# A change to a kernel

A Trainium2 kernel in raw Bass. Each change is traced through the code before it is run; then its result is given, and at the end why.

## The inputs

From the reference program:

~~~python
D_MODEL = 1024
BATCH = 1
SEQ = 256
DEPTH = 1
HEAD_DIM = 64
N_HEADS_FOX = 8
N_HEADS_MOBA = 8
FOX_WIDTH = N_HEADS_FOX * HEAD_DIM
MOBA_WIDTH = N_HEADS_MOBA * HEAD_DIM
MIX_WIDTH = FOX_WIDTH + MOBA_WIDTH
IN_WIDTH = 3 * FOX_WIDTH + 3 * MOBA_WIDTH + N_HEADS_FOX
Q_BLOCK = 128
MOBA_BLOCK = 256
MOBA_TOPK = 3
MOBA_Q_CHUNK = 64
NUM_BUCKETS = 32
MAX_DISTANCE = 128
N_EXPERTS = 32
TOP_K = 4
D_EXPERT = D_MODEL
SWIGLU_LIMIT = 7.0
SWIGLU_ALPHA = 1.702
EXPERT_ROW_BLOCK = 128
RMS_EPS = 1e-6
D_FF = 2816
F_GROUPS = 4
F_GROUP_CH = 128
F_WIDTH = F_GROUPS * F_GROUP_CH
DA_HEADS = 4
DA_HEAD_DIM = 64
DA_V_DIM = 2 * DA_HEAD_DIM
QK_WIDTH = DA_HEADS * 2 * DA_HEAD_DIM
V_WIDTH = DA_HEADS * DA_V_DIM
GATE_WIDTH = 2 * D_MODEL
IN_WIDTH_2 = F_WIDTH + 2 * QK_WIDTH + V_WIDTH + GATE_WIDTH
REL_BUCKETS = 32
REL_MAX_DIST = 128
NORM_EPS = 1e-6
SUBLN_EPS = 1e-5
_drawn_inputs = setup_inputs
def setup_inputs(seed=0):
    out = dict(first_inputs(seed))
    for name, value in second_inputs(seed + 1).items():
        if name != "x":
            out[name + "_2"] = value
    return out
def setup_inputs(seed=0):
    import zlib
    import numpy as np
    out = dict(_drawn_inputs(seed))
    spreads = {}
    factors = {'g_post_ffn': 3.39,
     'b_router': 2.841,
     'b_gate_up': 8.0,
     'b_down': 8.0,
     'ffn1_norm_2': 6.884,
     'mix_norm_2': 4.402,
     'lambda_q2_2': 37.52,
     'lambda_k2_2': 200.0,
     'subln_g_2': 179.325,
     'ffn2_norm_2': 29.562,
     'final_norm_2': 22.516,
     'rel_bias_2': 7.101,
     'lambda_k1_2': 4.118}
    for name, (base, spread) in spreads.items():
        noise = np.random.default_rng([zlib.crc32(name.encode()), seed]).standard_normal(out[name].shape)
        drawn = base * np.exp(spread * noise) if base else spread * noise
        out[name] = jnp.asarray(drawn.astype(out[name].dtype))
    for name, factor in factors.items():
        out[name] = (out[name] * factor).astype(out[name].dtype)
    return out
~~~

## The kernel

This version passes the check below. Parts that the changes do not touch are left out, as marked.

~~~python
import math
from contextlib import ExitStack
import concourse.bass as bass
import numpy as np
from concourse import mybir
F32 = mybir.dt.float32
F32R = mybir.dt.float32r
I32 = mybir.dt.int32
U32 = mybir.dt.uint32
ALU = mybir.AluOpType
ACT = mybir.ActivationFunctionType
AX = mybir.AxisListType.X
# ... lines 13 to 72 left out
def two_blocks(nc, a, const1, const2, out):
    with ExitStack() as ctx:
# ... lines 75 to 351 left out
        mv = mark()
        PIECESV = len(pieces)
# ... lines 354 to 358 left out
        HALF_GATES = mv[0] + KT
# ... lines 360 to 417 left out
        def last_piece(u):
            return next(n for n in (PIECES0, wo1_done, PIECESV, PIECES1, len(pieces)) if u["pieces"][-1] < n) - 1
# ... lines 420 to 600 left out
        def _(act):
# ... lines 602 to 616 left out
            def split_until(p):
                while split[0] <= p:
                    q = split[0]
                    if q in (0, 2):
                        act.wait_ge(sem("win_half" if q else "win_quarter"), 16)
                    elif q == 4 or pieces[q][0] != pieces[q - 1][0]:
                        slab_wait(act, pieces[q][0])
                    if q >= 4:
                        act.wait_ge(sem("piece_mm"), q - 3)
                    w, high, _ = piece_views(q)
                    f(high, w).then_inc(sem("split_high"), 1)
                    split[0] += 1
# ... lines 629 to 634 left out
            def copy_units(u0, u1):
                waiting = None
                for u in units[u0:u1]:
                    split_until(min(u["pieces"][-1] + 3, last_piece(u)))
                    if u["op"] in SUMMED:
                        act.wait_ge(*u["ready"])
                        f(second_of(u), PS[:, u["i"] % 4, T:2 * T]).then_inc(sem("unit_second"), 1)
                        if waiting is not None:
                            finish(waiting)
                        waiting = u
                        continue
                    if waiting is not None:
                        finish(waiting)
                        waiting = None
                    if u["eng"] != "A":
                        continue
                    src = PS[:, u["i"] % 4, 0:(T if u["kind"] == "T" else HALF)]
                    act.wait_ge(*u["ready"])
                    if u["op"] == "scale":
                        ins = nc.scalar.mul(u["dst"], src, DH ** -0.5)
                    else:
                        ins = f(u["dst"], src)
                    ins.then_inc(sem("unit_A"), 1)
                if waiting is not None:
                    finish(waiting)
            def norm(k, scale, bias):
                for tt in range(TT):
                    if k > 2 and tt and scale is not None:
                        split_until(split[0])
# ... lines 664 to 685 left out
            def norm_columns(k, scale, bias):
                if k >= 2:
                    split_until(split[0])
# ... lines 689 to 719 left out
            def post_norms_and_norm(scale, bias):
# ... lines 721 to 728 left out
                split_until(split[0])
# ... lines 730 to 733 left out
            split_until(1)
# ... lines 735 to 739 left out
            copy_units(m0[0], m0[0] + 6)
# ... lines 741 to 743 left out
            copy_units(m0[0] + 6, FORGET)
# ... lines 745 to 748 left out
            copy_units(FORGET, m1[0])
# ... lines 750 to 754 left out
            for p in range(NHEAD // 2 + 1):
# ... lines 756 to 778 left out
                if p in split_at:
                    split_until(PIECES0 + split_at[p])
            split_until(PIECES0 + 5)
# ... lines 782 to 784 left out
            split_until(wo1_done - 1)
            load_root()
            post_norm_and_norm(AB[:, 24:32], AB[:, 16:24])
            act.wait_ge(sem("router_part_mm"), 1)
            f(RPART, PS[:, 4, 0:T]).then_inc(sem("router_part"), 1)
            act.wait_ge(sem("router_max"), 1)
            for tt in range(TT):
                f(RT[:, tt, 16:20], RT[:, tt, 0:4], ACT.Exp, bias=RT[:, tt, 24:25],
                  accum_out=RT[:, tt, 25:26])
                f(RT[:, tt, 32:64], LG[:, tt, :], ACT.Exp, bias=RT[:, tt, 24:25]).then_inc(sem("router_exp"), 1)
            for h in range(2):
                act.wait_ge(sem("htok_mm"), 3 + h)
                f(XN[:, 1, h * HALF:(h + 1) * HALF], PS[:, 2 + h, :]).then_inc(sem("token_rows"), 1)
            act.wait_ge(sem("gates_mm"), 1)
            f(GTT, PS[:, 6, 0:T]).then_inc(sem("gates_sb"), 1)
            for s in ("sig", "sgt_sb", "y_A"):
                act.sem_inc(sem(s), 1)
            act.wait_ge(sem("counted"), 1)
            def gate(n, c):
                act.wait_ge(sem("gate_min"), n)
                act.wait_ge(sem("gated"), n - 1)
                f(SIG, GC, ACT.Sigmoid, scale=1.702).then_inc(sem("sig"), 1)
            def selections(b):
                def body(n, c):
                    act.wait_ge(sem("sgt_mm"), n)
                    f(SGT[b][c % INL], PS[:, ROW_BANK[c % INL], 0:T]).then_inc(sem("sgt_sb"), 1)
                return body
            def result(banks):
                def body(n, c):
                    act.wait_ge(sem("expert_down_mm"), n)
                    f(YS[c % INL], PS[:, banks[c % INL], :]).then_inc(sem("y_A"), 1)
                return body
            with act.Fori(0, NE // ACT_TURN) as i:
                for q in range(ACT_TURN):
                    e = i * ACT_TURN + q
                    n = load_count(act, e)
                    chunks(act, n, e, gate, [sem("sig")])
                    if q == 0:
                        chunks(act, n, e, result(EARLY_DOWN_BANK), [sem("y_A")])
                    chunks(act, n, e, selections(q % 2), [sem("sgt_sb")])
                    if q:
                        chunks(act, n, e, result(DOWN_BANK), [sem("y_A")])
            with crowded(act):
                to_spare(act, ("sig", "sgt_sb", "y_A"))
                with act.Fori(0, NE) as e:
                    for c in range(INL, NCH):
                        gate(spare(e, c), c)
                        selections(0)(spare(e, c), c)
                        result(DOWN_BANK)(spare(e, c), c)
                act.wait_ge(sem("combined"), spare(NE - 1, NCH - 1))
            load_root()
            act.wait_ge(sem("combined"), done(NE))
            post_norms_and_norm(VC[:, R_F1:R_F1 + 8], None)
            copy_units(m1[0], m2[0])
            split_until(down_done[0] - 1)
            load_root()
            norm(3, VC[:, R_MN:R_MN + 8], None)
            copy_units(m2[0], mv[0])
            act.wait_ge(sem("lam_dots"), 1)
            f(ST[0:1, 76:78], ST[0:1, 74:76], ACT.Exp).then_inc(sem("lam_exp"), 1)
            for g in range(4):
                if g:
                    split_until(PIECESV + g - 1)
                act.wait_ge(sem("four_mm"), g + 1)
                f(YT[:, g, :], PS[:, 6 + g % 2, 0:T]).then_inc(sem("four_sb"), 1)
            for t in range(8 + 2):
                if 2 <= t < 10:
                    s = t - 2
                    act.wait_ge(sem("diff_turned"), s + 1)
                    if s >= 2:
                        act.wait_ge(sem("diff_mixed"), s - 1)
                    f(PT2[:, s % 2, :], PS[:, 6 + s % 2, 0:T]).then_inc(sem("diff_turned_sb"), 1)
                if t < 8:
                    b = t % 3
                    act.wait_ge(sem("diff_max"), t + 1)
                    if t >= 3:
                        act.wait_ge(sem("diff_turned"), t - 2)
                    if t == 0:
                        act.wait_ge(sem("four_sb"), 4)
                        act.wait_ge(sem("four_mm"), 4)
                    for c in range(2):
                        ins = f(PD[b][:, c, :], PS[:, DIFF_BANKS[t % 2][c], 0:T], ACT.Exp,
# ... lines 867 to 872 stand in the diff
                f(area(11264 + s * P, P), PS[:, 4 + s // 4, (s % 4) * P:(s % 4 + 1) * P], ACT.Square,
                  accum_out=ST[:, 40 + s:41 + s]).then_inc(sem("sub_sums"), 1)
            act.wait_ge(sem("sub_scales"), 1)
            f(ST[:, 56:64], ST[:, 48:56], ACT.Sqrt).then_inc(sem("sub_sums"), 1)
            f(YTH, YT).then_inc(sem("fourier_high"), 1)
            copy_units(mv[0], HALF_GATES)
            act.wait_ge(sem("sub_turned"), 2)
            f(OTH[:, 2:4, :], PS[:, 7, :].rearrange("p (h t) -> p h t", h=2), scale=ST[:, 73:74]).then_inc(sem("sub_sb"), 1)
            copy_units(HALF_GATES, m3[0])
            for j in range(KT):
                split_until(branch_pieces[j] + 4)
                act.wait_ge(sem("merged"), j + 1)
                f(MH[:, j, :], MSUM[j % 2]).then_inc(sem("merged_high"), 1)
            split_until(wo_done - 1)
            load_root()
            norm(4, VC[:, R_F2:R_F2 + 8], None)
            copy_units(m3[0], m4[0])
            split_until(len(pieces) - 1)
            load_root()
            norm(5, None, None)
        @block.tensor
        def _(pe):
            mm = nc.tensor.matmul
            def three(out_, lhs, rhs, first, last, **kw):
                mm(out_, lhs[0], rhs[0], start=first, stop=False, **kw)
                mm(out_, lhs[0], rhs[1], start=False, stop=False, **kw)
                return mm(out_, lhs[1], rhs[0], start=False, stop=last, **kw)
            def pair(bank, high, low, k, first, last):
                mm(PS[:, bank, :].rearrange("p (a t) -> p a t", a=2), high, HT_PAIR[:, :, k, :], start=first, stop=False,
                   skip_group_check=True)
                return mm(PS[:, bank, 0:T], low, HT_PAIR[:, 0, k, :], start=False, stop=last, skip_group_check=True)
            def keep_on(n, bank):
                for _ in range(n):
                    mm(PS[:, bank, HALF - P:HALF], ident, ident, start=True, stop=True, skip_group_check=True)
            def tok_rows(p, tt, parts, kt0, bank, first, last):
                _, high, low = piece_views(p)
                t0 = slice(tt * P, (tt + 1) * P)
                for k in range(2):
                    ins = three(PS[:, bank, :], [x[:, kt0 + k, t0] for x in parts], (high[:, k, :], low[:, k, :]),
                                first and k == 0, last and k == 1, skip_group_check=True)
                return ins
            def tok_piece(p, parts, kt0, bank_of, first, last):
                pe.wait_ge(sem("split_low"), p + 1)
                for tt in range(TT):
                    ins = tok_rows(p, tt, parts, kt0, bank_of(tt), first, last)
                ins.then_inc(sem("piece_mm"), 1)
            def sum_rows(todo, parts, last_kt, ready=None):
                for p, kt0, h in todo[:-4]:
                    if ready is not None:
                        pe.wait_ge(sem(ready), kt0 + 2)
                    tok_piece(p, parts, kt0, lambda tt: 4 + 2 * tt + h, kt0 == 0, kt0 == last_kt)
                done_behind = {0: 1, 1: 2, 3: 1}
                for tt in range(TT):
                    for n in (0, 2, 1, 3):
                        p, kt0, h = todo[-4:][n]
                        if tt == 0:
                            pe.wait_ge(sem("split_low"), p + 1)
                            if ready is not None:
                                pe.wait_ge(sem(ready), kt0 + 2)
                        ins = tok_rows(p, tt, parts, kt0, 4 + 2 * tt + h, kt0 == 0, kt0 == last_kt)
                        if tt == 1 and n in done_behind:
                            ins.then_inc(sem("piece_mm"), done_behind[n])
                        elif n >= 2:
                            ins.then_inc(sem("first_rows_mm"), 1)
            def unit_products(u0, u1, x, fresh=None):
                for u in units[u0:u1]:
                    new = fresh is not None and u["i"] - u0 < (1 if u["kind"] == "T" else 2)
                    if u["i"] >= 4:
                        prev = units[u["i"] - 4]
                        pe.wait_ge(sem("unit_" + prev["eng"]), prev["ordinal"])
                    if u["kind"] == "T":
                        p = u["pieces"][0]
                        pe.wait_ge(sem("split_low"), p + 1)
                        _, high, low = piece_views(p)
                        for k in range(KT):
                            if new and fresh == 0:
                                pe.wait_ge(sem("ht1_low"), k + 1)
                            elif new:
                                pe.wait_ge(sem("ht_low"), KT * (fresh - 2) + max(k + 1, 2))
                            if u["op"] in SUMMED:
# ... lines 953 to 1326 left out
            unit_products(m2[0], mv[0], (HTH, HTL), fresh=3)
# ... lines 1328 to 1345 left out
            pe.wait_ge(sem("unit_A"), mv[1])
            pe.wait_ge(sem("unit_D"), mv[2])
# ... lines 1348 to 1361 left out
            def first_gate(half):
                u = units[mv[0]]
# ... lines 1364 to 1371 left out
            assert units[mv[0]]["i"] % 4 in DIFF_BANKS[0]
# ... lines 1373 to 1395 left out
            unit_products(mv[0] + 1, HALF_GATES, (HTH, HTL))
# ... lines 1397 to 1404 left out
            unit_products(HALF_GATES, m3[0], (HTH, HTL))
# ... lines 1406 to 1424 left out
        def _(dve):
# ... lines 1426 to 1434 left out
            def split_until(p):
                while split[0] <= p:
                    q = split[0]
                    dve.wait_ge(sem("split_high"), q + 1)
                    if q >= 4:
                        dve.wait_ge(sem("piece_mm"), q - 3)
                    w, high, low = piece_views(q)
                    v.tensor_tensor(low, w, high, ALU.subtract).then_inc(sem("split_low"), 1)
                    split[0] += 1
# ... lines 1444 to 1458 left out
            def copy_units(u0, u1):
                waiting = None
                for u in units[u0:u1]:
                    if u["op"] != "mul" and waiting:
                        hidden_low(*waiting)
                        waiting = None
                    split_to, first = min(u["pieces"][-1] + 3, last_piece(u)), PS[:, u["i"] % 4, 0:T]
                    if u["op"] in SUMMED:
                        second = second_of(u)
                        dve.wait_ge(sem("unit_second"), u["second"])
                        if u["op"] == "mul":
                            link(v.tensor_tensor(second, first, second, ALU.add))
                            dve.wait_ge(sem("unit_curve"), u["gate"])
                            v.tensor_tensor(u["gate_tile"], second, u["gate_tile"], ALU.mult).then_inc(sem("unit_D"), 1)
                        else:
                            v.tensor_tensor(u["dst"], first, second, ALU.add).then_inc(sem("unit_D"), 1)
                        split_until(split_to)
                        if u["op"] == "mul":
                            if waiting:
                                hidden_low(*waiting)
                            waiting = (u["gate_tile"], u["dst"])
                        continue
                    split_until(split_to)
                    if u["eng"] != "D":
                        continue
                    src = PS[:, u["i"] % 4, 0:(T if u["kind"] == "T" else HALF)]
                    dve.wait_ge(*u["ready"])
                    if u["op"] == "scale":
                        ins = v.tensor_scalar(u["dst"], src, DH ** -0.5, None, ALU.mult)
                    else:
                        ins = v.tensor_copy(u["dst"], src)
                    ins.then_inc(sem("unit_D"), 1)
                if waiting:
                    hidden_low(*waiting)
# ... lines 1493 to 1513 left out
            def norm(k, scale, bias, add=None):
                for tt in range(TT):
                    if add is not None:
                        add(tt, 0)
                        if tt:
                            split_until(split[0])
# ... lines 1520 to 1522 left out
            def norm_columns(k, scale, bias):
                if k < 2:
                    dve.wait_ge(sem("ada_cols"), 1 if k == 0 else 4)
                if k >= 2:
                    split_until(split[0])
# ... lines 1528 to 1619 left out
            split_until(1)
# ... lines 1621 to 1625 left out
            copy_units(m0[0], m0[0] + 4)
# ... lines 1627 to 1630 left out
            copy_units(m0[0] + 4, m0[0] + 6)
            distances()
            copy_units(m0[0] + 6, FORGET)
# ... lines 1634 to 1644 left out
            copy_units(FORGET, FORGET_SUM - 4)
            dve.wait_ge(sem("opening_D"), 3)
            for u in range(FORGET_SUM - 4, FORGET_SUM):
                copy_units(u, u + 1)
# ... lines 1649 to 1654 left out
            for u in range(FORGET_SUM, m1[0] - 2):
                copy_units(u, u + 1)
                ada_terms(2, u - FORGET_SUM + 4, u - FORGET_SUM + 5)
            copy_units(m1[0] - 2, m1[0] - 1)
            ada_terms(3, 0, 3)
            copy_units(m1[0] - 1, m1[0])
# ... lines 1661 to 1666 left out
            for p in range(NHEAD // 2 + 1):
# ... lines 1668 to 1693 left out
                if p in split_at:
                    split_until(PIECES0 + split_at[p])
# ... lines 1696 to 1704 left out
            split_until(PIECES0 + 5)
# ... lines 1706 to 1708 left out
            split_until(wo1_done - 1)
# ... lines 1710 to 1817 left out
                    dve.wait_ge(sem("combined"), before(e))
                    chunks(dve, n, e, gates(e, q % 2), [sem("sel_gates")])
                    dve.wait_ge(sem("first_half_mm"), before(e))
                    expert_row(ESEL[(q + 1) % 2], e + 1)
                    dve.wait_ge(sem("xt_mm"), done(e))
                    n_next = load_count(dve, e + 1)
                    select(e + 1)
                    chunks(dve, n, e, products, [sem("gate_min"), sem("up_clip"), sem("gated"), sem("product"), sem("hid")])
                    chunks(dve, n_next, e + 1, spread((q + 1) % 2), [sem("xt_sb")])
                    for turn, k in BUCKETS_AT[q]:
                        dve.wait_ge(sem("pool_kept"), 2)
                        bias_bucket(i * DVE_TURN + turn, i * DVE_TURN + k)
            with crowded(dve):
                to_spare(dve, ("gate_min", "up_clip", "gated", "product", "hid", "sel_gates"))
                with dve.Fori(0, NE) as e:
                    for c in range(INL, NCH):
                        n = spare(e, c)
                        dve.wait_ge(sem("combined"), n - 1)
                        if c == INL:
                            expert_row(ESEL[0], e)
                        select_spare(e, c)
                        gates(e, 0)(n, c)
                        spread(0)(n, c)
                        products(n, c)
                dve.wait_ge(sem("combined"), spare(NE - 1, NCH - 1))
            dve.wait_ge(sem("gg_in_1"), 16)
            post_gains(1, GGF, 0)
            post_mean(1, 0)
            post_gains(1, GGF, 1)
            post_sum(1, 0)
            post_mean(1, 1)
            post_sum(1, 1)
            row_mean(2, 0)
            row_root(2, 0)
            scaled_rows(0)
            row_mean(2, 1)
            split_until(split[0])
            row_root(2, 1)
            scaled_rows(1)
            norm_columns(2, VC[:, R_F1:R_F1 + 8], None)
            for h in range(4):
                copy_units(m1[0] + 10 + h if h else m1[0], m1[0] + 11 + h)
                high, low = BIAS_PARTS
                link(v.tensor_copy(high[:, h], BIAS2[:, h]))
                ins = v.tensor_tensor(low[:, h], BIAS2[:, h], high[:, h], ALU.subtract)
            link(ins)
            v.tensor_copy(ID_R2, ident).then_inc(sem("diff_ready"), 1)
            copy_units(m1[0] + 14, m2[0])
            split_until(down_done[0] - 1)
            norm(3, VC[:, R_MN:R_MN + 8], None, add_result(0.5, 0, "piece_mm", down_done[0]))
            copy_units(m2[0], mv[0])
            dve.wait_ge(sem("four_in"), 96)
            for j in range(2):
                link(v.tensor_tensor(LAMR[:, 2 * j, :], LAMR[:, 2 * j, :], LAMR[:, 2 * j + 1, :], ALU.mult))
                ins = v.tensor_reduce(ST[0:1, 74 + j:75 + j], LAMR[:, 2 * j, :], AX, ALU.add)
            ins.then_inc(sem("lam_dots"), 1)
            dve.wait_ge(sem("lam_exp"), 1)
            link(v.tensor_tensor(ST[0:1, 78:79], ST[0:1, 76:77], ST[0:1, 77:78], ALU.subtract))
            v.tensor_scalar(ST[0:1, 79:80], ST[0:1, 78:79], -1.0, -LAMBDA_INIT, ALU.mult, ALU.add).then_inc(sem("diff_ready"), 1)
            for g in range(4):
                dve.wait_ge(sem("four_pos_mm"), g + 1)
                if g >= 2:
                    dve.wait_ge(sem("four_mm"), g - 1)
                v.tensor_copy(GF[g % 2], PS[:, 4 + g % 2, :]).then_inc(sem("four_pos_sb"), 1)
                if g:
                    split_until(PIECESV + g - 1)
            dve.wait_ge(sem("lam_mm"), 1)
            link(v.tensor_copy(ST[:, 72:73], PS[:, 7, 0:1]))
            for t in range(8 + 1):
                if t < 8:
                    b = t % 3
                    m = ST[:, 16 + 2 * b:18 + 2 * b]
                    dve.wait_ge(sem("diff_mm"), t + 1)
                    b0 = DIFF_BANKS[t % 2][0]
                    link(v.tensor_reduce(m, PS[:, b0:b0 + 2, 0:T], AX, ALU.max))
                    v.tensor_scalar(m, m, -1.0, None, ALU.mult).then_inc(sem("diff_max"), 1)
                if t >= 1:
                    s = t - 1
                    pr, r = PD[s % 3], ST[:, 28 + 2 * (s % 3):30 + 2 * (s % 3)]
                    dve.wait_ge(sem("diff_exp"), s + 1)
# ... lines 1898 to 1903 stand in the diff
            link(v.reciprocal(ST[:, 64:72], ST[:, 56:64]))
            for qt in range(TT):
                for h in range(4):
# ... lines 1907 to 1915 stand in the diff
            stt(OTL[:, 0:2, :], two_heads[0], ST[:, 73:74], OTH[:, 0:2, :], ALU.mult, ALU.subtract).then_inc(sem("sub_sb_D"), 1)
            dve.wait_ge(sem("sub_sb"), 1)
            stt(OTL[:, 2:4, :], two_heads[1], ST[:, 73:74], OTH[:, 2:4, :], ALU.mult, ALU.subtract).then_inc(sem("sub_sb_D"), 1)
            copy_units(HALF_GATES, m3[0])
            dve.wait_ge(sem("unit_curve"), curves_done)
            def merged_low(j):
                dve.wait_ge(sem("merged_high"), j + 1)
                v.tensor_tensor(ML[:, j, :], MSUM[j % 2], MH[:, j, :], ALU.subtract).then_inc(sem("merged_low"), 1)
            for j in range(KT):
                dve.wait_ge(sem("piece_mm"), branch_pieces[j] + 1)
                if j:
                    dve.wait_ge(sem("merged"), j)
                link(v.tensor_tensor(MG, PS[:, j % 4, :], SGB[:, j, :, :].rearrange("p a b -> p (a b)"), ALU.mult))
                v.tensor_tensor(MSUM[j % 2], MG[:, 0:T], MG[:, T:2 * T], ALU.add).then_inc(sem("merged"), 1)
                split_until(branch_pieces[j] + 4)
                if j:
                    merged_low(j - 1)
            merged_low(KT - 1)
            split_until(wo_done - 1)
            norm(4, VC[:, R_F2:R_F2 + 8], None, add_result(1.0, 1, "piece_mm", wo_done))
            copy_units(m3[0], m4[0])
            split_until(len(pieces) - 1)
            add = add_result(0.5, 2, "piece_mm", down_done[1])
            for tt in range(TT):
                for h in range(2):
                    add(tt, h)
                row_scale(5, tt)
                if tt == 0:
                    dve.wait_ge(sem("fnr_in"), 16)
                for h in range(2):
                    cols = slice(h * HALF, (h + 1) * HALF)
                    stt(XN[:, tt, cols], X[:, tt, cols], ST[:, 6 + tt:7 + tt], FNR[:, cols], ALU.mult,
                        ALU.mult).then_inc(sem("result_ready"), 1)
NAMES = ["x", "c", "w_ada", "b_ada", "g_pre_mix", "g_post_mix", "w_in", "b_forget", "rel_bias", "w_out", "g_pre_ffn",
         "g_post_ffn", "w_router", "b_router", "w_gate_up", "b_gate_up", "w_down", "b_down", "positions_2",
         "rel_bias_2", "ffn1_norm_2", "ffn1_wg_2", "ffn1_wu_2", "ffn1_wd_2", "mix_norm_2", "w_in_2", "lambda_q1_2",
         "lambda_k1_2", "lambda_q2_2", "lambda_k2_2", "subln_g_2", "w_fourier_out_2", "w_attn_out_2", "w_out_2",
         "ffn2_norm_2", "ffn2_wg_2", "ffn2_wu_2", "ffn2_wd_2", "final_norm_2"]
def kernel(**inputs):
    import concourse.bacc as bacc
    from concourse.bass_utils import run_bass_kernel_spmd
    nc = bacc.Bacc("TRN2", target_bir_lowering=False, num_devices=1, dynamic_dma_scratch_size=4096)
    arrays = {n: np.ascontiguousarray(inputs[n]) for n in NAMES}
    arrays["tables"], arrays["fourier_tables"] = tables()
    aps = {n: nc.dram_tensor("in_" + n, x.shape, mybir.dt.from_np(x.dtype), kind="ExternalInput").ap()
           for n, x in arrays.items()}
    out = nc.dram_tensor("out", (1, T, D), F32, kind="ExternalOutput").ap()
    two_blocks(nc, aps, aps["tables"], aps["fourier_tables"], out)
    r = run_bass_kernel_spmd(nc, [{"in_" + n: x for n, x in arrays.items()}], core_ids=[0])
    return r.results[0]["out"]
~~~

## The check

Each version is built for the chip and then run in the instruction-level simulator with its race detector on. The run must end, and the outputs must be finite and agree with the reference within bounds. A version can fail by a data race, a semaphore race, a deadlock, NaN or inf, wrong values, a read of memory that it has not written, or a refusal by the build. The simulator fills memory that was never written with NaN and refuses most reads of bytes that still belong to an earlier tile.

## Change 1, to the kernel above

~~~diff
--- before.py
+++ after.py
@@ -867,6 +867,8 @@
                                 bias=ST[:, 16 + 2 * b + c:17 + 2 * b + c],
                                 accum_out=ST[:, 22 + 2 * b + c:23 + 2 * b + c])
                     ins.then_inc(sem("diff_exp"), 1)
+                if t == 8:
+                    split_until(PIECESV + 3)
             load_root()
             act.wait_ge(sem("diff_mixed"), 8)
             for s in range(8):
@@ -1898,6 +1900,8 @@
                     link(v.reciprocal(r, ST[:, 22 + 2 * (s % 3):24 + 2 * (s % 3)]))
                     link(v.tensor_scalar(pr[:, 1, :], pr[:, 1, :], r[:, 1:2], ST[:, 72:73], ALU.mult, ALU.mult))
                     stt(pr[:, 0, :], pr[:, 0, :], r[:, 0:1], pr[:, 1, :], ALU.mult, ALU.add).then_inc(sem("diff_norm"), 1)
+            split_until(PIECESV + 3)
+            copy_units(mv[0], mv[0] + 1)
             dve.wait_ge(sem("sub_sums"), 8)
             v.tensor_scalar(ST[:, 48:56], ST[:, 40:48], 1.0 / P, 1e-5, ALU.mult, ALU.add).then_inc(sem("sub_scales"), 1)
             dve.wait_ge(sem("sub_sums"), 9)
@@ -1907,9 +1911,10 @@
                     ins = v.tensor_scalar(ON[:, qt, h, :], PS[:, 4 + qt, h * P:(h + 1) * P],
                                           ST[:, 64 + 4 * qt + h:65 + 4 * qt + h], None, ALU.mult)
                 ins.then_inc(sem("sub_scales"), 1)
+            copy_units(mv[0] + 1, mv[0] + 4)
             dve.wait_ge(sem("fourier_high"), 1)
             v.tensor_tensor(YTL, YT, YTH, ALU.subtract).then_inc(sem("fourier_low"), 1)
-            copy_units(mv[0], HALF_GATES)
+            copy_units(mv[0] + 4, HALF_GATES)
             dve.wait_ge(sem("sub_turned"), 1)
             two_heads = [PS[:, 6 + b, :].rearrange("p (h t) -> p h t", h=2) for b in range(2)]
             link(v.tensor_scalar(OTH[:, 0:2, :], two_heads[0], ST[:, 73:74], None, ALU.mult))
~~~

### Trace

1. The hunks, in order.
- ACT, diff loop: at `t == 8`, `split_until(PIECESV + 3)` is added. It touches piece high parts and `split_high`, waits on `piece_mm`, and perhaps waits for a slab.
- DVE, after the diff loop: `split_until(PIECESV + 3)` and `copy_units(mv[0], mv[0] + 1)` are added before the `sub_sums` wait. They touch `split_low`, bank `units[mv[0]]["i"] % 4`, and the unit semaphores.
- DVE, after the ON rows: `copy_units(mv[0] + 1, mv[0] + 4)` is added before the `fourier_high` wait.
- DVE, after YTL: the old range now starts at `mv[0] + 4`.

2. ACT split. The g loop ran `split_until(PIECESV + g - 1)` for g = 1, 2, 3, so pieces through PIECESV+2 are split. The new call handles q = PIECESV+3 if nothing has gone further. Is its slot free? The call waits on `piece_mm` >= q-3 = PIECESV, which means PIECESV pieces are finished, the last being index q-4. That piece belongs to the units before `mv[0]`, whose products `unit_products(m2[0], mv[0], ...)` precede the diff work on PE. The slot wait stands inside the call, so an early position does not overwrite the slot.

3. Place of that split. At t = 8, ACT first copies s = 6 to PT2. The split then comes before t = 9, where s = 7 waits `diff_turned` >= 8. The split needs only pieces below PIECESV and the slab load, not `diff_turned`. No printed line ties it to a later ACT action.

4. DVE split. For q = PIECESV+3 it waits `split_high` >= q+1, given by step 2, and the same `piece_mm` count. ACT reaches its split after s = 6, needing `diff_turned` 7 and `diff_mixed` 5. DVE has issued all eight `diff_norm` increments before its own split. This one closes through the matching `split_high`.

5. Which path does unit `mv[0]` take in `copy_units`? `HALF_GATES = mv[0] + KT` with KT = 8, and `first_gate` takes `units[mv[0]]`, so these are gate units. The merge multiplies by `SGB` after `dve.wait_ge(sem("unit_curve"), curves_done)`. ACT's ordinary path holds only `nc.scalar.mul` and the copy `f(u["dst"], src)`; DVE's holds only a scale and a copy. Neither applies a curve. In `copy_units`, the only remaining ACT action that can apply a curve is `finish(waiting)`, which is reached only for `u["op"] in SUMMED`. The set's definition and the body of `finish` are left out, but these printed branches put a gate with a curve in SUMMED.

6. The summed path on DVE for `mv[0]` begins with `dve.wait_ge(sem("unit_second"), u["second"])`, then adds bank columns 0:T and the second half and increments `unit_D`. The increment comes from ACT: `f(second_of(u), PS[:, u["i"] % 4, T:2 * T]).then_inc(sem("unit_second"), 1)`. ACT performs it for unit `mv[0]` in its own `copy_units(mv[0], HALF_GATES)`, which the diff does not move.

7. Does ACT reach that call? Its order after the diff loop is `load_root()`, `diff_mixed` >= 8, eight Square reductions incrementing `sub_sums` to 8, then `act.wait_ge(sem("sub_scales"), 1)`, Sqrt (`sub_sums` 9), YTH, and only then `copy_units(mv[0], HALF_GATES)`. The first `sub_scales` increment is the DVE instruction `v.tensor_scalar(ST[:, 48:56], ...)`, which now stands after `copy_units(mv[0], mv[0] + 1)`.

8. The values by hand. DVE holds at `unit_second` >= second(mv[0]), while the semaphore has second(mv[0])-1, the summed units before `mv[0]`. ACT holds at `sub_scales` >= 1 with value 0. Could an earlier ACT line copy this second half? The last preceding unit call ends at `mv[0]` exclusive, and the added ACT line only splits pieces. The circle is DVE `unit_second` → ACT copy → ACT `sub_scales` → DVE scale instruction → DVE `unit_second`. Timing cannot open it. The Trainium skill's hang page names an unsatisfiable set of semaphore waits as a cause of hangs.

9. In the old order, DVE issued the scales, ON rows and YTL before `mv[0]`; ACT issued YTH and then the second half. Every edge ran forward there.

10. Third hunk. Units `mv[0]+1` to `mv[0]+3` now precede YTL. ACT's YTH precedes its unit copies and waits for none of DVE's new actions except `sub_scales` 1, so taken alone this place adds no circle. PE needs of `fourier_low` among lines 1406 to 1424 are left out. The last range begins at `mv[0]+4`, so the ranges are gapless and no unit is added twice.

11. Weighing: the circle in step 8 is met on every schedule, before any output of the gates, and no new race is met earlier in the printed lines. The remaining doubt is the unseen SUMMED set. The forecast is a hang, with DVE on `unit_second` and ACT on `sub_scales`.

Verdict before the run: it deadlocks (chance of passing: 8 in 100).

### Result

The version deadlocked.

~~~text
DeadlockException: Deadlock detected!
simulate(): machine quiescent with 29 timeline(s) still parked — deadlock:
  core 0 I-16300: parked on SemWait { wait: SyncWait { sync_type: semaphore, id: 203, ant_name: Some("unit_D"), wait_mode: sem_ge_imm, wait_value: Some(61), wait_reg: None }, receive_overhead_ns: 12 }
  core 0 I-21149: parked on SemWait { wait: SyncWait { sync_type: semaphore, id: 202, ant_name: Some("unit_second"), wait_mode: sem_ge_imm, wait_value: Some(45), wait_reg: None }, receive_overhead_ns: 7 }
  core 0 I-2309: parked on SemWait { wait: SyncWait { sync_type: semaphore, id: 216, ant_name: Some("sub_scales"), wait_mode: sem_ge_imm, wait_value: Some(1), wait_reg: None }, receive_overhead_ns: 8 }
[cut]
~~~

## Trying a fix

Step 8 found this fault: `unit_second` >= 45 is DVE's wait for unit `mv[0]`, and `sub_scales` >= 1 is ACT's wait before Sqrt. A repair must issue the first scale instruction ahead of that unit copy, which keeps the copy ahead of the ON rows.

~~~diff
--- before.py
+++ after.py
@@ -1902,7 +1902,7 @@
                     stt(pr[:, 0, :], pr[:, 0, :], r[:, 0:1], pr[:, 1, :], ALU.mult, ALU.add).then_inc(sem("diff_norm"), 1)
             split_until(PIECESV + 3)
-            copy_units(mv[0], mv[0] + 1)
             dve.wait_ge(sem("sub_sums"), 8)
             v.tensor_scalar(ST[:, 48:56], ST[:, 40:48], 1.0 / P, 1e-5, ALU.mult, ALU.add).then_inc(sem("sub_scales"), 1)
+            copy_units(mv[0], mv[0] + 1)
             dve.wait_ge(sem("sub_sums"), 9)
             link(v.reciprocal(ST[:, 64:72], ST[:, 56:64]))
~~~

ACT now receives `sub_scales` 1, runs Sqrt and YTH and copies the second half of `mv[0]`, so DVE passes 45. The parked `unit_D` >= 61 is likely PE's bank wait for `mv[0] + 4`, which suggests that PE reaches the first four gates without YTL. The remaining risk is a gate tile that shares bytes with YT, which YTL now reads later, or a PE wait in left-out lines. Both seem less likely than a pass. Chance of passing: 82 in 100.

The patched version passed the check.

The run confirms that the circle is gone and that the first four gates can be drained before `YTL`; the patched version was not run on a chip. The patch cures the fault and gives up draining `mv[0]` ahead of the `sub_sums` 8 wait. The "must issue" in the try above is too strong: ACT could instead copy that unit's second half before its `sub_scales` wait, which was not tried. The try's reading of `unit_D` 61 guesses at left-out PE lines. No hunk was tested alone.

## Why change 1 failed

The rule comes from the code: two in-order engines each wait for an increment that the other issues only after its own wait. In the kernel before the change, the scales, the ON rows and `YTL` all came before `mv[0]` on DVE, so ACT had its first `sub_scales` increment before DVE asked for the unit's second half.

A chip would hang too: the waits are unsatisfiable in any timing (not run).

The trace in hindsight. The forecast was right, by the real cause. Steps 6 to 8 decided it.

Step 5 inferred SUMMED membership from printed branches, since the set is left out; the parked `unit_second` wait supports it. Step 2 took the piece order around PIECESV from left-out lines. Step 10 left open the PE need of `fourier_low`. The patched version drains `mv[0]` to `mv[0] + 3` before `YTL` and passes, so that need does not block the first four gates. The added splits remain in the patched version, so they are no fault by this check. The trace named no second fault.

To carry over. When a drain is moved earlier on one engine, find the engine that increments the semaphore it waits for, and check whether that engine must first pass a wait fed by an instruction now behind the moved drain.
